# A change to a kernel

A Trainium2 kernel in Tile. Each change is traced through the code before it is run; then its result is given, and at the end why.

## The inputs

From the reference program:

~~~python
D_MODEL = 2048
BATCH = 1
SEQ = 256
DEPTH = 2
N_A_LAYERS = DEPTH // 2
N_B_LAYERS = DEPTH - N_A_LAYERS
MEM_LEN = 256
MEM_HEADS = 4
MEM_HEAD_DIM = 128
MEM_WIDTH = MEM_HEADS * MEM_HEAD_DIM
MIX_WIDTH = D_MODEL
POOL_WIDTH = MIX_WIDTH - MEM_WIDTH
POOL_WINDOWS = (2, 4, 8, 16)
N_POOL_GROUPS = len(POOL_WINDOWS)
POOL_GROUP = POOL_WIDTH // N_POOL_GROUPS
DIFF_HEAD_DIM = 64
DIFF_V_DIM = 2 * DIFF_HEAD_DIM
DIFF_HEADS = POOL_WIDTH // DIFF_V_DIM
DIFF_QK_WIDTH = DIFF_HEADS * DIFF_HEAD_DIM
DIFF_V_WIDTH = DIFF_HEADS * DIFF_V_DIM
KV_WIDTH = 2 * DIFF_QK_WIDTH + DIFF_V_WIDTH
ROPE_THETA = 500000.0
ROPE_DIM = DIFF_HEAD_DIM // 4
D_FF = 4 * D_MODEL
Q_BLOCK = 128
EPS = 1e-6
NEG_INF = -1e30
kernel_name = 'yoco_pool_diffattn_memory_hybrid'
_drawn_inputs = setup_inputs
def setup_inputs(seed: int = 0) -> dict:
    key = jax.random.key(seed)
    ks = jax.random.split(key, 20)
    f32 = jnp.float32
    def nrm(k, shape, scale):
        return jax.random.normal(k, shape, f32) * scale
    def gain(k, shape, noise=0.02):
        return 1.0 + noise * jax.random.normal(k, shape, f32)
    return {
        'x': nrm(ks[0], (BATCH, SEQ, D_MODEL), 1.0),
        'mem': nrm(ks[1], (BATCH, MEM_LEN, D_MODEL), 1.0),
        'mix_norm': gain(ks[2], (DEPTH, D_MODEL)),
        'w_in': nrm(ks[3], (DEPTH, D_MODEL, MIX_WIDTH), D_MODEL ** -0.5),
        'w_out': nrm(ks[4], (DEPTH, MIX_WIDTH, D_MODEL), 0.5 * MIX_WIDTH ** -0.5),
        'mem_norm': gain(ks[5], (DEPTH, D_MODEL)),
        'w_mem_kv': nrm(ks[6], (DEPTH, D_MODEL, 2 * MEM_WIDTH), D_MODEL ** -0.5),
        'mem_q_norm': gain(ks[7], (DEPTH, MEM_HEAD_DIM)),
        'mem_k_norm': gain(ks[8], (DEPTH, MEM_HEAD_DIM)),
        'ffn_norm': gain(ks[9], (DEPTH, D_MODEL)),
        'w_ff1': nrm(ks[10], (DEPTH, D_MODEL, D_FF), D_MODEL ** -0.5),
        'w_ff2': nrm(ks[11], (DEPTH, D_FF, D_MODEL), 0.5 * D_FF ** -0.5),
        'pool_w': nrm(ks[12], (N_A_LAYERS, N_POOL_GROUPS, POOL_GROUP, POOL_GROUP), POOL_GROUP ** -0.5),
        'pool_scale': gain(ks[13], (N_A_LAYERS, POOL_WIDTH), 0.1),
        'kv_norm': gain(ks[14], (D_MODEL,)),
        'w_kv': nrm(ks[15], (D_MODEL, KV_WIDTH), D_MODEL ** -0.5),
        'k_norm': gain(ks[16], (DIFF_HEAD_DIM,)),
        'q_norm': gain(ks[17], (N_B_LAYERS, DIFF_HEAD_DIM)),
        'diff_lambda': nrm(ks[18], (N_B_LAYERS, 4, DIFF_HEAD_DIM), 0.1),
        'subln_norm': gain(ks[19], (N_B_LAYERS, DIFF_V_DIM)),
    }
def setup_inputs(seed=0):
    import zlib
    import numpy as np
    out = dict(_drawn_inputs(seed))
    spreads = {}
    factors = {'mix_norm': 6.318,
     'mem_norm': 8.0,
     'mem_q_norm': 8.0,
     'mem_k_norm': 8.0,
     'ffn_norm': 3.539,
     'kv_norm': 8.0,
     'k_norm': 8.0,
     'q_norm': 8.0,
     'subln_norm': 8.0}
    for name, (base, spread) in spreads.items():
        noise = np.random.default_rng([zlib.crc32(name.encode()), seed]).standard_normal(out[name].shape)
        drawn = base * np.exp(spread * noise) if base else spread * noise
        out[name] = __import__('jax').numpy.asarray(drawn.astype(out[name].dtype))
    for name, factor in factors.items():
        out[name] = (out[name] * factor).astype(out[name].dtype)
    return out
~~~

## The kernel

This version passes the check below. Parts that the changes do not touch are left out, as marked.

~~~python
import math
from contextlib import ExitStack
import numpy as np
import concourse.bass as bass
import concourse.tile as tile
from concourse import mybir
from concourse._compat import with_exitstack
F32 = mybir.dt.float32
F32R = mybir.dt.float32r
BF16 = mybir.dt.bfloat16
AF = mybir.ActivationFunctionType
ALU = mybir.AluOpType
AX = mybir.AxisListType
PSUM = bass.MemoryType.PSUM
P = 128
T = 256
NK = 16
HEADS = 12
EPS = 1e-6
LAM_INIT = 0.8 - 0.6 * math.exp(-0.3)
NH = 725
NBLK = 5796
# ... lines 23 to 32 stand in the diff
    AHEAD = 4
    def __init__(self, nc, wst, wpool):
        self.nc, self.wst, self.wpool = nc, wst, wpool
        self.order = []
        self.pos = 0
        self.loaded = 0
        self.raw = {}
        self.split = {}
        self.done = 0
    def load(self, upto):
        while self.loaded < min(upto, NH):
            h = self.loaded
            n = min(1024, (NBLK - 8 * h) * P)
            t = self.wpool.tile([P, 1024], F32, tag="raw", bufs=3, name=f"raw{h}")
# ... lines 47 to 50 left out
            self.raw[h] = t
            self.loaded += 1
    def fill(self, q):
        nq = NBLK // 4
        while self.done < min(q + 1 + self.AHEAD, nq):
            i = self.done
            self.load(i // 2 + 3)
            src = self.raw[i // 2][:, (i % 2) * 512 : (i % 2) * 512 + 512]
            hi = self.wpool.tile([P, 512], F32R, tag="hi", bufs=5, name=f"hi{i}")
            lo = self.wpool.tile([P, 512], F32R, tag="lo", bufs=5, name=f"lo{i}")
            self.nc.scalar.copy(hi, src)
            self.nc.vector.tensor_sub(lo, src, hi.bitcast(F32))
            self.split[i] = (hi, lo)
            if i % 2:
                del self.raw[i // 2]
            self.done += 1
    def block(self, what):
        q, j = divmod(self.pos, 4)
        self.fill(q)
        self.order.append(what)
        self.pos += 1
        hi, lo = self.split[q]
        s = slice(j * P, j * P + P)
        if j == 3:
            del self.split[q]
        return hi[:, s], lo[:, s]
    def wide(self, what):
# ... lines 78 to 80 left out
        self.order.append(what)
# ... lines 82 to 84 left out
def trunk(ctx: ExitStack, tc: tile.TileContext, xT, memT, par, lam, cst, wst, yT):
    nc = tc.nc
    cp = ctx.enter_context(tc.tile_pool(name="cp", bufs=1))
    sp = ctx.enter_context(tc.tile_pool(name="sp", bufs=1))
    wp = ctx.enter_context(tc.tile_pool(name="wp", bufs=1))
    tp = ctx.enter_context(tc.tile_pool(name="tp", bufs=1))
# ... lines 91 to 96 stand in the diff
        pend.setdefault(now[0] + d, []).append(fn)
    def tick():
        now[0] += 1
        for fn in pend.pop(now[0], []):
            fn()
# ... lines 102 to 108 stand in the diff
    def stt(out, a, s, b, op0, op1, **kw):
        nc.vector.scalar_tensor_tensor(out=out, in0=a, scalar=s, in1=b, op0=op0, op1=op1, **kw)
    param = cp.tile([P, NPAR], F32, name="param")
    const = cp.tile([P, NCST], F32, name="const")
    lamt = cp.tile([P, NLAM], F32, name="lamt")
    memraw = sp.tile([P, NK, T], F32, tag="S1", name="memraw")
    resid = cp.tile([P, NK, T], F32, name="resid")
    nc.sync.dma_start(param, par)
# ... lines 117 to 121 left out
    feed.load(1)
    load_mem(1, 2)
    feed.load(2)
    load_mem(3, 2)
    feed.load(3)
    nc.sync.dma_start(const, cst)
# ... lines 128 to 144 stand in the diff
        l = vt("rs_l")
        nc.scalar.activation(l, mean, AF.Ln, bias=eps)
        h = vt("rs_h")
        nc.scalar.activation(h, l, AF.Exp, bias=lnc, scale=-0.5)
        t = vt("rs_t")
        nc.scalar.activation(t, h, AF.Square)
        t2 = vt("rs_t2")
        stt(t2, mean, EPS, t, ALU.add, ALU.mult)
# ... lines 153 to 159 stand in the diff
        nc.vector.tensor_mul(w[3], w[2], v)
        stt(out, w[3], 3.0 * CN * CN, w[1], ALU.subtract, ALU.mult, reverse0=True)
    def stat(name):
        return pp.tile([P, T], F32, tag="st", bufs=1, name=name)
    def split_gain(dst, src, g):
        nc.scalar.activation(dst[:, 0:T], src, AF.Copy, scale=g)
        stt(dst[:, T : 2 * T], src, g, dst[:, 0:T].bitcast(F32), ALU.mult, ALU.subtract)
    def split_plain(dst, src):
        nc.scalar.copy(dst[:, 0:T], src)
        nc.vector.tensor_sub(dst[:, T : 2 * T], src, dst[:, 0:T].bitcast(F32))
    def a_part(ps, w, l, n, ks, xs, first=True, last=True):
        for i, k in enumerate(ks):
            hi, lo = feed.block((w, l, k, n, 1))
            nc.tensor.matmul(ps, hi, xs[:, k, :], start=first and i == 0, stop=False)
            nc.tensor.matmul(
                ps[:, T : 2 * T], lo, xs[:, k, 0:T], start=False, stop=last and i == len(ks) - 1
            )
            if feed.pos % 4 == 0:
                tick()
    def c_tile(ps, w, l, n, ks, xs):
        for i, k in enumerate(ks):
            hi, lo = feed.block((w, l, k, n, 1))
            nc.tensor.matmul(ps[:, 0:T], hi, xs[:, k, 0:T], start=i == 0, stop=False)
            nc.tensor.matmul(ps[:, 0:T], hi, xs[:, k, T : 2 * T], start=False, stop=False)
            nc.tensor.matmul(ps[:, 0:T], lo, xs[:, k, 0:T], start=False, stop=i == len(ks) - 1)
            if feed.pos % 4 == 0:
                tick()
    def wide_step(ps, what, xs, k):
        hi, lo = feed.wide(what)
        for t in range(2):
            xh = xs[:, k, t * P : t * P + P]
            xl = xs[:, k, T + t * P : T + t * P + P]
            nc.tensor.matmul(ps[t], xl, hi, start=k == 0, stop=False)
            nc.tensor.matmul(ps[t], xh, hi, start=False, stop=False)
            nc.tensor.matmul(ps[t], xh, lo, start=False, stop=k == NK - 1)
        tick()
    def b_tile(ps, w, l, c, xs):
        for k in range(NK):
            wide_step(ps, (w, l, k, c, 4), xs, k)
    def rstd_from(name):
        st = stat("st_" + name)
        nc.tensor.matmul(st, ones_d, acc[name], start=True, stop=True)
# ... lines 202 to 227 stand in the diff
        nc.scalar.activation(q, src, AF.Copy, scale=gq)
        nc.scalar.activation(sq, src, AF.Square)
        y = tp.tile([P, 2], F32, tag="m2", bufs=12, name="mq_y")
        def stats():
# ... lines 232 to 238 stand in the diff
            nc.vector.tensor_mul(v2, st[:, 0:4].rearrange("p (a b) -> p a b", b=2)[:, :, 0], cols[1])
            nc.vector.tensor_scalar_add(v2, v2, EPS)
            rsqrt_cols(y, v2)
            nc.vector.tensor_mul(y, y, cols[0])
        def scores():
            s = pp.tile([P, 2, T], F32, tag="s", bufs=2, name="ms")
            for t in range(2):
                nc.tensor.matmul(s[:, t, :], q[:, t * P : t * P + P], k, start=True, stop=True)
            m = tp.tile([P, 2], F32, tag="m2", bufs=12, name="mm_max")
            nc.vector.tensor_reduce(out=m, in_=s, axis=AX.X, op=ALU.max, negate=True)
            nc.vector.tensor_mul(m, m, y)
            z = tp.tile([P, 2], F32, tag="m2", bufs=12, name="mm_sum")
            for t in range(2):
                nc.scalar.activation(
                    e[:, t, :], s[:, t, :], AF.Exp, bias=m[:, t : t + 1], scale=y[:, t : t + 1],
                    accum_out=z[:, t : t + 1],
                )
            zr = tp.tile([P, 2], F32, tag="m2", bufs=12, name="mm_rec")
# ... lines 257 to 259 left out
        def turn():
            t4 = pp.tile([P, 2, T], F32, tag="t", bufs=1, name="mt")
            for mb in range(2):
                for t in range(2):
                    nc.tensor.transpose(
                        t4[:, mb, t * P : t * P + P], e[:, t, mb * P : mb * P + P], ident
                    )
            nc.scalar.copy(pT, t4)
        def pv():
            o = pp.tile([P, T], F32, tag="o", bufs=1, name="mo")
            for mb in range(2):
                nc.tensor.matmul(o, v(mb), pT[:, mb, :], start=mb == 0, stop=mb == 1)
            nc.scalar.copy(out[:, 0:T], o)
            nc.vector.tensor_sub(out[:, T : 2 * T], o, out[:, 0:T].bitcast(F32))
        at(2, stats)
        at(3, scores)
        at(7, turn)
        at(9, pv)
    def mem_gain(l):
# ... lines 279 to 291 stand in the diff
            nc.gpsimd.tensor_mul(sq, src, src)
        nc.gpsimd.tensor_add(acc[key], acc[key], sq)
    def resid_add(ps, n):
        nc.vector.tensor_add(resid[:, n, :], resid[:, n, :], ps[:, 0:T])
        nc.vector.tensor_add(resid[:, n, :], resid[:, n, :], ps[:, T : 2 * T])
    def resid_done(n, splits):
        for dst, g in splits:
            split_gain(dst[:, n, :], resid[:, n, :], gcol(g + n))
        add_square("x", resid[:, n, :], n == 0)
    def ffn(l, xs, sz, last):
        zs = {}
        r = [None]
        def up(q):
            z = sp.tile([P, NK, 512], F32R, tag=sz[q % 2], name=f"z{l}_{q}")
            zs[q] = z
            for i in range(NK):
                ps = mmt("ff1")
                a_part(ps, "w_ff1", l, q * NK + i, range(NK), xs)
                if r[0] is None:
                    r[0] = rstd_from("x")
                c = vt("ff_c")
                nc.scalar.copy(c, ps[:, T : 2 * T])
                y = vt("ff_y")
                nc.vector.tensor_add(y, ps[:, 0:T], c)
                stt(y, y, 0.0, r[0], ALU.max, ALU.mult)
                z2 = vt("ff_z2")
                nc.scalar.activation(z2, y, AF.Square)
                nc.scalar.copy(z[:, i, 0:T], z2)
                nc.vector.tensor_sub(z[:, i, T : 2 * T], z2, z[:, i, 0:T].bitcast(F32))
        def down(q, done):
            z = zs.pop(q)
            for n in range(NK):
                ps = mmt("ff2")
                end = l == 1 and q == 3 and n == NK - 1
                for i in range(NK):
                    hi, lo = feed.block(("w_ff2", l, q * NK + i, n, 1))
                    a, b = i == 0, i == NK - 1
# ... lines 329 to 332 left out
                    else:
                        nc.tensor.matmul(ps, hi, z[:, i, :], start=a, stop=False)
                        nc.tensor.matmul(ps[:, T : 2 * T], lo, z[:, i, 0:T], start=False, stop=b)
                    if feed.pos % 4 == 0:
                        tick()
# ... lines 338 to 357 left out
    mk = big[:, 3264:4288].rearrange("p (h t) -> p h t", h=4)
# ... lines 359 to 364 left out
    mv = cp.tile([P, 2, 512], F32, name="mv")
    mems = sp.tile([P, NK, 512], F32R, tag="S0", name="mems0")
    xs = sp.tile([P, NK, 512], F32R, tag="S2", name="xs0")
    def mem_chunk(k):
        split_gain(mems[:, k, :], memraw[:, k, :], gcol(G_MEM + k))
        add_square("mem", memraw[:, k, :], k == 0)
    def x_chunk(k):
# ... lines 372 to 379 stand in the diff
        if k % 2 == 0 and k + 5 < NK:
            load_mem(k + 5, min(2, NK - k - 5))
        if k % 2 == 0:
# ... lines 383 to 410 stand in the diff
        mem_head(
            ps[:, 0:T], mqg0, x_c, mk[:, h, :], lambda mb, h=h: mv[:, mb, h * P : h * P + P],
            ebuf[h % 2], pTb, cat[:, 12 + h, :],
        )
    pooled = sp.tile([P, 12, 512], F32R, tag="S1", name="pooled")
    def group_u(g):
        up = ups[g % 2]
        for c in range(3):
            ps = mmt("u")
            c_tile(ps, "w_in", 0, 3 * g + c, range(NK), xs)
            nc.vector.tensor_mul(up[:, c, 16:], ps[:, 0:T], x_r[0])
# ... lines 422 to 424 left out
        for i in range(g + 1):
            d = 1 << i
            lo = 2 * d - 1
            nxt = sbs[i % 2]
            steps.append((nxt[:, :, lo:], cur[:, :, lo:], cur[:, :, lo - d : 272 - d]))
            cur = nxt
        for i, (o, a, b) in enumerate(steps):
            at(i + 1, lambda o=o, a=a, b=b: nc.vector.tensor_add(o, a, b))
        res = sbs[(g + 1) % 2][:, :, 16:]
        def mean():
            stt(res, cur[:, :, 16:], 1.0 / w, up[:, :, 16:], ALU.mult, ALU.subtract)
            inv = const[:, C_INV : C_INV + w].unsqueeze(1).to_broadcast([P, 3, w])
            nc.vector.tensor_mul(res[:, :, 0:w], cur[:, :, 16 : 16 + w], inv)
            nc.vector.tensor_sub(res[:, :, 0:w], res[:, :, 0:w], up[:, :, 16 : 16 + w])
        at(g + 2, mean)
        for c in range(3):
            at(g + 3 + c, lambda c=c: split_plain(pooled[:, 3 * g + c, :], res[:, c, :]))
    def group_w(g):
        for n in range(3):
            ps = pp.tile([P, 512], F32, tag="s", bufs=2, name="pw")
            for i in range(3):
                hi, lo = feed.block(("pool_w", g, i, n, 1))
                x_i = pooled[:, 3 * g + i, :]
                nc.tensor.matmul(ps[:, 0:T], hi, x_i[:, 0:T], start=i == 0, stop=False)
                nc.tensor.matmul(ps[:, 0:T], hi, x_i[:, T : 2 * T], start=False, stop=False)
                nc.tensor.matmul(ps[:, 0:T], lo, x_i[:, 0:T], start=False, stop=i == 2)
# ... lines 451 to 468 stand in the diff
    group_u(2)
    group_w(3)
    group_u(1)
    group_w(2)
    group_u(0)
    group_w(1)
    def last_group():
# ... lines 476 to 483 stand in the diff
    down(lambda n: resid_done(n, [(x_kv, G_KV), (x_mx, G_MIX + 16)]))
# ... lines 485 to 520 stand in the diff
        nc.sync.dma_start(t, memT[:, 4 * p : 4 * p + 4, :])
        for k in range(4):
            at(
                6 + 2 * k,
                lambda k=k: split_gain(mems1[:, 4 * p + k, :], t[:, k, :], gcol(G_MEM + 16 + 4 * p + k)),
# ... lines 526 to 542 stand in the diff
                vv[:, t, 512 * c : 512 * c + 512], ps[t], AF.Copy, scale=c1[0][:, t : t + 1]
            )
# ... lines 545 to 566 stand in the diff
        lt = vt("lt")
        nc.vector.tensor_mul(lt[:, 0:64], lp[:, 2 * i, :], lp[:, 2 * i + 1, :])
        nc.vector.tensor_reduce(out=ld[:, i : i + 1], in_=lt[:, 0:64], axis=AX.X, op=ALU.add)
    le = tp.tile([P, 2], F32, tag="m2", bufs=12, name="le")
    nc.scalar.activation(le, ld, AF.Exp)
    nlam = cp.tile([P, 1], F32, name="nlam")
    nc.vector.tensor_sub(nlam, le[:, 1:2], le[:, 0:1])
# ... lines 574 to 623 stand in the diff
            for m, q in enumerate((q1, q2)):
                kk = kT[hh : hh + 64, 6 * m + j, :]
                nc.tensor.matmul(s1[:, m, :], q[hh : hh + 64, P:T], kk, start=True, stop=False)
                nc.tensor.matmul(s1[:, m, P:T], idb, mkb, start=False, stop=True)
            for m, q in enumerate((q1, q2)):
                kk = kT[hh : hh + 64, 6 * m + j, 0:P]
                nc.tensor.matmul(s0[:, m, :], q[hh : hh + 64, 0:P], kk, start=True, stop=False)
                nc.tensor.matmul(s0[:, m, :], idb, mkb, start=False, stop=True)
            mx = tp.tile([P, 4], F32, tag="m4", bufs=6, name="mx")
            z = tp.tile([P, 4], F32, tag="m4", bufs=6, name="z")
            for i, t, s, e in ((0, 1, s1, e1), (2, 0, s0, e0)):
                mi = mx[:, i : i + 2]
                nc.vector.tensor_reduce(out=mi, in_=s, axis=AX.X, op=ALU.max, negate=True)
                nc.vector.tensor_mul(mi, mi, yh[:, t, :])
                for m in range(2):
                    nc.scalar.activation(
                        e[:, m, :], s[:, m, :], AF.Exp, bias=mx[:, i + m : i + m + 1],
                        scale=yh[:, t, m : m + 1], accum_out=z[:, i + m : i + m + 1],
                    )
            zr = tp.tile([P, 4], F32, tag="m4", bufs=6, name="zr")
            nc.vector.reciprocal(zr, z)
            zl = tp.tile([P, 2], F32, tag="m2", bufs=12, name="zl")
            nc.vector.tensor_scalar_mul(zl, zr.rearrange("p (i m) -> p i m", m=2)[:, :, 1], nlam)
            for i, e, dst in ((0, e1, a[:, P : P + T]), (1, e0, a[:, 0:P])):
                nc.vector.tensor_scalar_mul(e[:, 1, :], e[:, 1, :], zl[:, i : i + 1])
                stt(dst, e[:, 0, :], zr[:, 2 * i : 2 * i + 1], e[:, 1, :], ALU.mult, ALU.add)
        def turn():
            t3 = pp.tile([P, 384], F32, tag="t", bufs=1, name="dt")
            for i in range(3):
                nc.tensor.transpose(t3[:, i * P : i * P + P], a[:, i * P : i * P + P], ident)
            nc.scalar.copy(aT, t3)
        def pv():
            o = pp.tile([P, 2, P], F32, tag="o", bufs=1, name="do")
            hs = slice(h * P, h * P + P)
# ... lines 658 to 660 left out
            osb = tp.tile([P, 2, P], F32, tag="osb", bufs=2, name="osb")
            nc.vector.tensor_copy(osb, o)
            ss = tp.tile([P, 2], F32, tag="m2", bufs=12, name="o_ss")
            junk = vt("o_sq")
            for t in range(2):
                nc.scalar.activation(
                    junk[:, t * P : t * P + P], osb[:, t, :], AF.Square, accum_out=ss[:, t : t + 1]
                )
            v = tp.tile([P, 2], F32, tag="m2", bufs=12, name="o_v")
            nc.vector.tensor_scalar(
                out=v, in0=ss, scalar1=1.0 / P, scalar2=EPS, op0=ALU.mult, op1=ALU.add
            )
            yo = tp.tile([P, 2], F32, tag="m2", bufs=12, name="o_y")
            rsqrt_cols(yo, v)
            for t in range(2):
                nc.vector.tensor_scalar_mul(osb[:, t, :], osb[:, t, :], yo[:, t : t + 1])
            def back():
                f = pp.tile([P, T], F32, tag="st", bufs=1, name="o_t")
                for t in range(2):
                    nc.tensor.transpose(f[:, t * P : t * P + P], osb[:, t, :], ident)
                split_gain(cat1[:, h, :], f, gsub)
            at(4, back)
# ... lines 683 to 703 stand in the diff
        mem_head(
            ps[:, 0:T], mqg1, c1, mk1[:, h, :], lambda mb, h=h: mv1[:, mb, h * P : h * P + P],
# ... lines 706 to 712 stand in the diff
        queue.dma_start(yT[:, n, :], resid[:, n, :])
    down(store)
    assert feed.pos == NBLK, feed.pos
    return feed.order
def _constants():
    c = np.zeros((P, NCST), np.float32)
    c[:, C_ID : C_ID + P] = np.eye(P)
    c[:, C_MASK : C_MASK + P] = np.where(np.arange(P)[None, :] > np.arange(P)[:, None], -1e30, 0.0)
# ... lines 721 to 733 stand in the diff
    p = np.zeros((P, NPAR), np.float32)
    for l in range(2):
        p[:, G_MIX + 16 * l : G_MIX + 16 * l + 16] = a["mix_norm"][l].reshape(16, P).T
        p[:, G_MEM + 16 * l : G_MEM + 16 * l + 16] = a["mem_norm"][l].reshape(16, P).T
        p[:, G_FFN + 16 * l : G_FFN + 16 * l + 16] = a["ffn_norm"][l].reshape(16, P).T
        p[:, G_MQ + l] = a["mem_q_norm"][l]
# ... lines 740 to 751 stand in the diff
    import concourse.bacc as _bacc
    from concourse.bass_utils import run_bass_kernel_spmd as _run
    a = {k: np.asarray(v) for k, v in inputs.items()}
    def chunks(v):
        return np.ascontiguousarray(v.reshape(T, NK, P).transpose(2, 1, 0))
    arrays = {
        "in_x": chunks(a["x"][0]),
        "in_mem": chunks(a["mem"][0]),
        "in_par": _params(a),
        "in_lam": np.ascontiguousarray(np.broadcast_to(a["diff_lambda"][0].reshape(1, NLAM), (P, NLAM))),
# ... lines 762 to 764 left out
    args = [
        nc.dram_tensor(n, v.shape, mybir.dt.from_np(v.dtype), kind="ExternalInput").ap()
        for n, v in arrays.items()
    ]
    args.append(nc.dram_tensor("in_w", (NH, P, 1024), F32, kind="ExternalInput").ap())
    args.append(nc.dram_tensor("out_y", (P, NK, T), F32, kind="ExternalOutput").ap())
    with tile.TileContext(nc) as tc:
        order = trunk(tc, *args)
    w = np.zeros((NH, P, 1024), np.float32)
# ... lines 774 to 784 stand in the diff
    y = r.results[0]["out_y"]
    return np.ascontiguousarray(y.transpose(2, 1, 0)).reshape(1, T, NK * P)
~~~

## The check

Each version is built for the chip and then run in the instruction-level simulator with its race detector on. The run must end, and the outputs must be finite and agree with the reference within bounds. A version can fail by a data race, a semaphore race, a deadlock, NaN or inf, wrong values, a read of memory that it has not written, or a refusal by the build. The simulator fills memory that was never written with NaN and refuses most reads of bytes that still belong to an earlier tile. Tile gives a tile its slot at its first write; tiles of one tag take their slots in the order in which the code first writes them, while other ready work may be reordered; a deadlock over slots is found when the kernel is built. The race detector takes semaphore waits and drains, with what follows from them, as order. Queue order serves between TensorE's matmuls and transposes, except in the row-tile case below; on another engine it does not order a compute instruction's write after an earlier compute instruction's read, whatever the distance. It also counts as data races, when nothing orders them, two engines on one PSUM bank and 32-partition quadrant, reads included; two matmuls from different row tiles of one tiling mode into one bank and quadrant; and two Pool instructions in which different Q7 cores both read or both write the same 16 partitions, the cores being counted from each operand's start partition. A wait on an engine's compute instruction covers its earlier compute instructions. Most reads of SBUF or PSUM bytes last written under another tensor's name are refused, padding included.

## Change 1, to the kernel above

~~~diff
--- before.py
+++ after.py
@@ -23,10 +23,11 @@
 CN = 0.5 ** (1.0 / 3.0)
 LNC = math.log(CN)
 G_MIX, G_MEM, G_FFN, G_KV = 0, 32, 64, 96
-G_PS, G_MQ, G_MK, G_QN, G_KN, G_SUB = 112, 124, 126, 128, 130, 132
-NPAR = 133
-C_ID, C_MASK, C_COS, C_SIN, C_INV = 0, 128, 256, 512, 768
-NCST = 784
+G_PS, G_MQ, G_MK, G_QN, G_KN, G_SUB = 112, 124, 126, 128, 129, 130
+G_QR, G_KR = 131, 163
+NPAR = 195
+C_ID, C_MASK, C_COS, C_SIN, C_INV = 0, 128, 256, 288, 320
+NCST = 336
 NLAM = 256
 WIN = (2, 4, 8, 16)
 class Feed:
@@ -91,6 +92,7 @@
     pp = ctx.enter_context(tc.tile_pool(name="pp", bufs=1, space=PSUM))
     nc.scalar.preload_act_table_set("natural_log_exp_and_others")
     feed = Feed(nc, wst, wp)
+    acc = {}
     pend = {}
     now = [0]
     def at(d, fn):
@@ -102,7 +104,7 @@
     def flush():
         while pend:
             tick()
-    def vt(name, bufs=9):
+    def vt(name, bufs=8):
         return tp.tile([P, T], F32, tag="v", bufs=bufs, name=name)
     def mmt(name):
         return pp.tile([P, 512], F32, tag="mm", bufs=3, name=name)
@@ -128,17 +130,13 @@
     nc.sync.dma_start(lamt, lam)
     ident = const[:, C_ID : C_ID + P]
     ones_d = cp.tile([P, P], F32, name="ones_d")
-    ones_h = cp.tile([P, P], F32, name="ones_h")
-    ones_b = cp.tile([P, P], F32, name="ones_b")
+    ones_h = cp.tile([P, 2], F32, name="ones_h")
     eps = cp.tile([P, 1], F32, name="eps")
     lnc = cp.tile([P, 1], F32, name="lnc")
     nc.vector.memset(ones_d, 1.0 / 2048)
     nc.vector.memset(eps, EPS)
     nc.vector.memset(lnc, LNC)
     nc.gpsimd.memset(ones_h, 1.0 / 128)
-    nc.gpsimd.memset(ones_b, 0.0)
-    nc.gpsimd.memset(ones_b[0:64, 0:64], 1.0 / 64)
-    nc.gpsimd.memset(ones_b[64:128, 64:128], 1.0 / 64)
     def gcol(c):
         return param[:, c : c + 1]
     def rsqrt(out, mean):
@@ -153,7 +151,7 @@
         stt(out, t2, 3.0 * CN * CN, h, ALU.subtract, ALU.mult, reverse0=True)
     def rsqrt_cols(out, v):
         n = v.shape[-1]
-        w = [tp.tile([P, 8], F32, tag="w8", bufs=8, name="rc")[:, :n] for _ in range(4)]
+        w = [tp.tile([P, 16], F32, tag="w8", bufs=8, name="rc")[:, :n] for _ in range(4)]
         nc.scalar.activation(w[0], v, AF.Ln)
         nc.scalar.activation(w[1], w[0], AF.Exp, bias=lnc, scale=-0.5)
         nc.vector.tensor_mul(w[2], w[1], w[1])
@@ -202,26 +200,97 @@
         r = cp.tile([P, T], F32, tag="r_" + name, name="r_" + name)
         rsqrt(r, st)
         return r
-    def columns(name, bc):
-        t = pp.tile([P, 512], F32, tag="t", bufs=1, name="tc_" + name)
+    def columns(name):
+        st = stat("tc_" + name)
         for i in range(2):
-            nc.tensor.transpose(t[:, i * P : i * P + P], bc[:, i * P : i * P + P], ident)
+            nc.tensor.matmul(
+                st[:, 2 * i : 2 * i + 2], acc[name][:, i * P : i * P + P], ones_d[:, 0:2],
+                start=True, stop=True,
+            )
+        v = tp.tile([P, 2], F32, tag="m2", bufs=12, name="cv")
+        nc.vector.tensor_scalar_add(v, st[:, 0:4].rearrange("p (a b) -> p a b", b=2)[:, :, 0], EPS)
         col = cp.tile([P, 2], F32, tag="c_" + name, name="c_" + name)
-        nc.vector.tensor_copy(col, t.rearrange("p (a b) -> p a b", b=P)[:, 0:2, 0])
+        rsqrt_cols(col, v)
         col2 = cp.tile([P, 2], F32, tag="d_" + name, name="d_" + name)
         nc.vector.tensor_mul(col2, col, col)
         return col, col2
-    def mem_norm(src, r, gain, dst, lag=2):
-        nc.vector.tensor_mul(dst, src, r)
-        sq = vt("mn_sq")
-        nc.scalar.activation(sq, dst, AF.Square)
-        def stats():
-            st = stat("st_mn")
-            nc.tensor.matmul(st, ones_h, sq, start=True, stop=True)
-            y = vt("mn_y")
-            rsqrt(y, st)
-            stt(dst, dst, gain, y, ALU.mult, ALU.mult)
-        at(lag, stats)
+    def key_rows(ps, cols, d):
+        n = 512 // d
+        raw = tp.tile([P, 2, 512], F32, tag="rows", bufs=2, name="krow")
+        v = tp.tile([P, 2, n], F32, tag="w16", bufs=6, name="kv")
+        for t in range(2):
+            nc.scalar.activation(raw[:, t, :], ps[t], AF.Copy, scale=cols[0][:, t : t + 1])
+            sq = tp.tile([P, 512], F32, tag="rowsq", bufs=1, name="ksq")
+            nc.scalar.activation(sq, raw[:, t, :], AF.Square)
+            nc.vector.tensor_reduce(
+                out=v[:, t, :], in_=sq.rearrange("p (h d) -> p h d", d=d), axis=AX.X, op=ALU.add
+            )
+        v = v.rearrange("p t n -> p (t n)")
+        nc.vector.tensor_scalar(out=v, in0=v, scalar1=1.0 / d, scalar2=EPS, op0=ALU.mult, op1=ALU.add)
+        y = tp.tile([P, 2 * n], F32, tag="w16", bufs=6, name="ky")
+        rsqrt_cols(y, v)
+        for t in range(2):
+            rows = raw[:, t, :].rearrange("p (h d) -> p h d", d=d)
+            yb = y[:, t * n : t * n + n].unsqueeze(2).to_broadcast([P, n, d])
+            nc.vector.tensor_mul(rows, rows, yb)
+        return raw
+    def query_rows(ps, cols):
+        raw = tp.tile([P, 2, 512], F32, tag="rows", bufs=2, name="qrow")
+        v = tp.tile([P, 16], F32, tag="w16", bufs=6, name="qv")
+        for t in range(2):
+            nc.scalar.copy(raw[:, t, :], ps[t])
+            sq = tp.tile([P, 512], F32, tag="rowsq", bufs=1, name="qsq")
+            nc.scalar.activation(sq, raw[:, t, :], AF.Square, scale=0.125)
+            nc.vector.tensor_reduce(
+                out=v[:, 8 * t : 8 * t + 8], in_=sq.rearrange("p (h d) -> p h d", d=64),
+                axis=AX.X, op=ALU.add,
+            )
+            nc.vector.tensor_scalar(
+                out=v[:, 8 * t : 8 * t + 8], in0=v[:, 8 * t : 8 * t + 8],
+                scalar1=cols[1][:, t : t + 1], scalar2=EPS, op0=ALU.mult, op1=ALU.add,
+            )
+        return raw, v
+    def query_scale(v, cols):
+        y = tp.tile([P, 16], F32, tag="y16", bufs=3, name="qy")
+        rsqrt_cols(y, v)
+        for t in range(2):
+            nc.vector.tensor_scalar_mul(
+                y[:, 8 * t : 8 * t + 8], y[:, 8 * t : 8 * t + 8], cols[0][:, t : t + 1]
+            )
+        return y
+    def rope(raw, tabs):
+        for t in range(2):
+            rows = raw[:, t, :].rearrange("p (h d) -> p h d", d=64)
+            c, s = (x[:, 16 * t : 16 * t + 16].unsqueeze(1) for x in tabs)
+            a = tp.tile([P, 8, 16], F32, tag="rope_a", bufs=2, name="ra")
+            b = tp.tile([P, 8, 16], F32, tag="rope_b", bufs=2, name="rb")
+            nc.vector.tensor_mul(a, rows[:, :, 0:16], c.to_broadcast([P, 8, 16]))
+            nc.vector.tensor_mul(
+                b[:, :, 0:8], rows[:, :, 8:16], s[:, :, 0:8].to_broadcast([P, 8, 8])
+            )
+            nc.vector.tensor_mul(
+                b[:, :, 8:16], rows[:, :, 0:8], s[:, :, 8:16].to_broadcast([P, 8, 8])
+            )
+            nc.vector.tensor_add(rows[:, :, 0:16], a, b)
+    def rope_tables(g, name):
+        tabs = []
+        for i, c in enumerate((C_COS, C_SIN)):
+            t = cp.tile([P, 32], F32, name=f"{name}{i}")
+            gb = param[:, g + 16 * i : g + 16 * i + 16].unsqueeze(1).to_broadcast([P, 2, 16])
+            nc.vector.tensor_mul(
+                t.rearrange("p (a b) -> p a b", a=2),
+                const[:, c : c + 32].rearrange("p (a b) -> p a b", a=2), gb,
+            )
+            tabs.append(t)
+        return tabs
+    def turn_rows(raw, i, dst, g):
+        t4 = pp.tile([P, 2, T], F32, tag="t", bufs=1, name="tr")
+        for c in range(2):
+            for t in range(2):
+                nc.tensor.transpose(
+                    t4[:, c, t * P : t * P + P], raw[:, t, (i + c) * P : (i + c) * P + P], ident
+                )
+        nc.scalar.activation(dst, t4, AF.Copy, scale=g)
     def mem_head(src, gq, cols, k, v, e, pT, out):
         q = tp.tile([P, T], F32, tag="q", bufs=2, name="mq")
         sq = vt("mq_sq")
@@ -232,7 +301,7 @@
             st = stat("st_mq")
             for t in range(2):
                 nc.tensor.matmul(
-                    st[:, 2 * t : 2 * t + 2], sq[:, t * P : t * P + P], ones_h[:, 0:2],
+                    st[:, 2 * t : 2 * t + 2], sq[:, t * P : t * P + P], ones_h,
                     start=True, stop=True,
                 )
             v2 = tp.tile([P, 2], F32, tag="m2", bufs=12, name="mq_v")
@@ -279,13 +348,12 @@
         g = cp.tile([P, 1], F32, tag=f"mqg{l}", name=f"mqg{l}")
         nc.vector.tensor_scalar_mul(g, gcol(G_MQ + l), 128.0 ** -0.5)
         return g
-    acc = {}
     def add_square(key, src, first, act=False):
         if first:
             acc[key] = tp.tile([P, T], F32, tag="acc", bufs=2, name="acc")
             nc.gpsimd.tensor_mul(acc[key], src, src)
             return
-        sq = tp.tile([P, T], F32, tag="psq", bufs=3, name="psq")
+        sq = tp.tile([P, T], F32, tag="psq", bufs=2, name="psq")
         if act:
             nc.scalar.activation(sq, src, AF.Square)
         else:
@@ -372,8 +440,10 @@
         split_gain(xs[:, k, :], resid[:, k, :], gcol(G_MIX + k))
         add_square("x", resid[:, k, :], k == 0, act=True)
     mem_chunk(0)
-    kps = [mmt("mk0") for _ in range(3)] + [pp.tile([P, 512], F32, tag="o", bufs=1, name="mk0")]
+    kps = [mmt("mk0") for _ in range(2)]
     vps = [pp.tile([P, 512], F32, tag="s", bufs=2, name="mv0") for _ in range(2)]
+    mem_c = []
+    at(30, lambda: mem_c.extend(columns("mem")))
     for k in range(NK):
         if k + 1 < NK:
             mem_chunk(k + 1)
@@ -383,28 +453,20 @@
             load_x(k, 2)
         if k >= 4:
             x_chunk(k - 4)
-        if k == 14:
-            mem_r = rstd_from("mem")
-        for n in range(4):
-            hi, lo = feed.block(("w_mem_kv", 0, k, n, 1))
-            ps = kps[n][:, 0:T]
-            nc.tensor.matmul(ps, hi, mems[:, k, 0:T], start=k == 0, stop=False)
-            nc.tensor.matmul(ps, hi, mems[:, k, T : 2 * T], start=False, stop=False)
-            nc.tensor.matmul(ps, lo, mems[:, k, 0:T], start=False, stop=k == NK - 1)
-        tick()
+        wide_step(kps, ("w_mem_kv", 0, k, 0, 4), mems, k)
         wide_step(vps, ("w_mem_kv", 0, k, 1, 4), mems, k)
     for k in range(12, NK):
         x_chunk(k)
-    mem_c = columns("mem", mem_r)
-    for n in range(4):
-        mem_norm(kps[n][:, 0:T], mem_r, gcol(G_MK + 0), mk[:, n, :], 2 + n)
+    mrow = key_rows(kps, mem_c, P)
+    for i in range(2):
+        at(4 + i, lambda i=i: turn_rows(mrow, 2 * i, mk[:, 2 * i : 2 * i + 2, :], gcol(G_MK)))
     for t in range(2):
         nc.scalar.activation(mv[:, t, :], vps[t], AF.Copy, scale=mem_c[0][:, t : t + 1])
     cat = sp.tile([P, NK, 512], F32R, tag="S0", name="cat0")
     mqg0 = mem_gain(0)
     x_r, x_c = [], []
     at(3, lambda: x_r.append(rstd_from("x")))
-    at(5, lambda: x_c.extend(columns("x", x_r[0])))
+    at(4, lambda: x_c.extend(columns("x")))
     for h in range(4):
         ps = mmt("mq0")
         c_tile(ps, "w_in", 0, 12 + h, range(NK), xs)
@@ -451,18 +513,19 @@
                 if feed.pos % 4 == 0:
                     tick()
             split_gain(cat[:, 3 * g + n, :], ps[:, 0:T], gcol(G_PS + 3 * g + n))
-    def out_tiles(l, cat, ks, lead, fx, between):
+    def out_tiles(l, cat, lead, ks, fx, between):
         first = [mmt("wo") for _ in range(3)]
-        for n in range(3):
-            a_part(first[n], "w_out", l, n, ks[:lead], cat, last=False)
+        for i, part in enumerate(lead):
+            for n in range(3):
+                a_part(first[n], "w_out", l, n, part, cat, first=i == 0, last=False)
         between()
         for n in range(NK):
             if n < 3:
                 ps = first[n]
-                a_part(ps, "w_out", l, n, ks[lead:], cat, first=False)
+                a_part(ps, "w_out", l, n, ks, cat, first=False)
             else:
                 ps = mmt("wo")
-                a_part(ps, "w_out", l, n, ks, cat)
+                a_part(ps, "w_out", l, n, sum(lead, []) + ks, cat)
             resid_add(ps, n)
             resid_done(n, [(fx, G_FFN + 16 * l)])
     group_u(3)
@@ -476,8 +539,8 @@
         group_w(0)
         flush()
     fx = sp.tile([P, NK, 512], F32R, tag="S2", name="fx0")
-    order0 = [9, 10, 11, 6, 7, 8, 3, 4, 5, 12, 13, 14, 15, 0, 1, 2]
-    out_tiles(0, cat, order0, 13, fx, last_group)
+    lead0 = [9, 10, 11, 6, 7, 8, 3, 4, 5, 12, 13, 14, 15]
+    out_tiles(0, cat, [lead0], [0, 1, 2], fx, last_group)
     down = ffn(0, fx, ("S1", "S0"), False)
     x_kv = sp.tile([P, NK, 512], F32R, tag="S2", name="x_kv")
     x_mx = sp.tile([P, NK, 512], F32R, tag="S1", name="x_mx")
@@ -485,36 +548,6 @@
     kv = sp.tile([P, 6144], F32, tag="big", name="big1")
     kT = kv[:, 0:3072].rearrange("p (c t) -> p c t", c=12)
     vv = kv[:, 3072:6144].rearrange("p (a d) -> p a d", a=2)
-    def rope_tables(g, scale):
-        tabs = []
-        for i, c in enumerate((C_COS, C_SIN)):
-            t = cp.tile([P, T], F32, tag=f"rope{i}", name=f"rope{i}")
-            nc.vector.tensor_scalar(
-                out=t, in0=const[:, c : c + T], scalar1=gcol(g + i), scalar2=scale,
-                op0=ALU.mult, op1=ALU.mult,
-            )
-            tabs.append(t)
-        return tabs
-    swap = [i + 8 for i in range(8)] + list(range(8)) + list(range(16, 32))
-    def k_norm(src, r, tabs, dst, lag=2):
-        raw = tp.tile([P, T], F32, tag="raw2", bufs=3, name="qk_raw")
-        nc.vector.tensor_mul(raw, src, r)
-        sq = vt("qk_sq")
-        nc.scalar.activation(sq, raw, AF.Square)
-        sh = vt("qk_sh")
-        nc.vector.stream_shuffle(sh, raw, swap)
-        t1 = vt("qk_t1")
-        nc.gpsimd.tensor_mul(t1, raw, tabs[0])
-        nc.vector.tensor_mul(sh, sh, tabs[1])
-        t3 = vt("qk_t3")
-        nc.vector.tensor_add(t3, t1, sh)
-        def stats():
-            st = stat("st_qk")
-            nc.tensor.matmul(st, ones_b, sq, start=True, stop=True)
-            y = vt("qk_y")
-            rsqrt(y, st)
-            nc.vector.tensor_mul(dst, t3, y)
-        at(lag, stats)
     mems1 = sp.tile([P, NK, 512], F32R, tag="S0", name="mems1")
     def mem_again(p):
         t = wp.tile([P, 4, T], F32, tag="raw", bufs=3, name="memraw1")
@@ -526,17 +559,30 @@
             )
     for p in range(4):
         at(46 + 9 * p, lambda p=p: mem_again(p))
-    r1 = None
-    ktab = rope_tables(G_KN, 1.0)
-    for n in range(12):
-        ps = mmt("k1")
-        c_tile(ps, "w_kv", 0, n, range(NK), x_kv)
-        if r1 is None:
-            r1 = rstd_from("x")
-            c1 = columns("x", r1)
-        k_norm(ps[:, 0:T], r1, ktab, kT[:, n, :])
+    ktab = rope_tables(G_KR, "krope")
+    qtab = rope_tables(G_QR, "qrope")
+    qcol = cp.tile([P, 1], F32, name="qcol")
+    nc.vector.tensor_scalar_mul(qcol, gcol(G_QN), 0.125)
+    def pair_of_banks(c, name):
+        if c % 2:
+            return [pp.tile([P, 512], F32, tag="s", bufs=2, name=name) for _ in range(2)]
+        return [mmt(name) for _ in range(2)]
+    c1 = []
+    at(6, lambda: c1.extend(columns("x")))
     for c in range(3):
-        ps = [pp.tile([P, 512], F32, tag="s", bufs=2, name="v1") if c % 2 else mmt("v1") for _ in range(2)]
+        ps = pair_of_banks(c, "k1")
+        b_tile(ps, "w_kv", 0, c, x_kv)
+        rows = key_rows(ps, c1, 64)
+        rope(rows, ktab)
+        for i in range(2):
+            at(
+                6 + i,
+                lambda i=i, c=c, rows=rows: turn_rows(
+                    rows, 2 * i, kT[:, 4 * c + 2 * i : 4 * c + 2 * i + 2, :], gcol(G_KN)
+                ),
+            )
+    for c in range(3):
+        ps = pair_of_banks(c + 1, "v1")
         b_tile(ps, "w_kv", 0, 3 + c, x_kv)
         for t in range(2):
             nc.scalar.activation(
@@ -545,22 +591,27 @@
     att = sp.tile([P, 8192], F32, tag="S2", name="att")
     mk1 = att[:, 0:1024].rearrange("p (h t) -> p h t", h=4)
     mqg1 = mem_gain(1)
-    for n in range(4):
-        ps = mmt("mk1")
-        c_tile(ps, "w_mem_kv", 1, n, range(NK), mems1)
-        mem_norm(ps[:, 0:T], mem_r, gcol(G_MK + 1), mk1[:, n, :])
-    ps = [pp.tile([P, 512], F32, tag="s", bufs=2, name="mv1") for _ in range(2)]
+    ps = pair_of_banks(0, "mk1")
+    b_tile(ps, "w_mem_kv", 1, 0, mems1)
+    mrow1 = key_rows(ps, mem_c, P)
+    for i in range(2):
+        at(5 + i, lambda i=i: turn_rows(mrow1, 2 * i, mk1[:, 2 * i : 2 * i + 2, :], gcol(G_MK + 1)))
+    ps = pair_of_banks(1, "mv1")
     b_tile(ps, "w_mem_kv", 1, 1, mems1)
-    mv1 = att[:, 1024:2048].rearrange("p (a d) -> p a d", a=2)
+    mv1 = mv
     for t in range(2):
         nc.scalar.activation(mv1[:, t, :], ps[t], AF.Copy, scale=mem_c[0][:, t : t + 1])
-    e1b = [att[:, 2048 + i * 512 : 2560 + i * 512].rearrange("p (m t) -> p m t", m=2) for i in range(2)]
-    e0b = [att[:, 3072 + i * 256 : 3328 + i * 256].rearrange("p (m t) -> p m t", m=2) for i in range(2)]
-    ab = [att[:, 3584 + i * 384 : 3968 + i * 384] for i in range(2)]
-    aTb = [att[:, 4352 + i * 384 : 4736 + i * 384] for i in range(2)]
-    pT1 = att[:, 5120:5632].rearrange("p (a t) -> p a t", a=2)
-    qb = [att[:, 5632 + i * 256 : 5888 + i * 256] for i in range(6)]
-    em1 = [att[:, 7168 + i * 512 : 7680 + i * 512].rearrange("p (a t) -> p a t", a=2) for i in range(2)]
+    off = [1024]
+    def carve(n):
+        off[0] += n
+        return att[:, off[0] - n : off[0]]
+    e1b = [carve(512).rearrange("p (m t) -> p m t", m=2) for _ in range(2)]
+    e0b = [carve(256).rearrange("p (m t) -> p m t", m=2) for _ in range(2)]
+    ab = [carve(384) for _ in range(2)]
+    aTb = [carve(384) for _ in range(2)]
+    pT1 = carve(512).rearrange("p (a t) -> p a t", a=2)
+    qb = [carve(512).rearrange("p (m t) -> p m t", m=2) for _ in range(4)]
+    em1 = [carve(512).rearrange("p (a t) -> p a t", a=2) for _ in range(2)]
     lp = lamt.rearrange("p (a d) -> p a d", a=4)
     ld = tp.tile([P, 2], F32, tag="m2", bufs=12, name="ld")
     for i in range(2):
@@ -574,50 +625,16 @@
     nc.vector.tensor_scalar_add(nlam, nlam, -LAM_INIT)
     gsub = cp.tile([P, 1], F32, name="gsub")
     nc.vector.tensor_scalar_mul(gsub, gcol(G_SUB), 1.0 - LAM_INIT)
-    ones_p = cp.tile([P, 2], F32, name="ones_p")
-    nc.vector.tensor_copy(ones_p, ones_b[:, 0:P:64])
     idb = cp.tile([P, P], BF16, name="idb")
     nc.vector.tensor_copy(idb, ident)
     mkb = cp.tile([P, P], BF16, name="mkb")
     nc.vector.tensor_copy(mkb, const[:, C_MASK : C_MASK + P])
     cat1 = sp.tile([P, NK, 512], F32R, tag="S0", name="cat1")
-    def q_rope(src, dst, sq):
-        raw = tp.tile([P, T], F32, tag="raw2", bufs=3, name="q_raw")
-        nc.scalar.copy(raw, src)
-        nc.scalar.activation(sq, raw, AF.Square)
-        sh = vt("q_sh")
-        nc.vector.stream_shuffle(sh, raw, swap)
-        t1 = vt("q_t1")
-        nc.gpsimd.tensor_mul(t1, raw, qtab[0])
-        nc.vector.tensor_mul(sh, sh, qtab[1])
-        nc.vector.tensor_add(dst, t1, sh)
-    def pair_stats(sqs, y):
-        def go():
-            st = stat("st_q")
-            for t in range(2):
-                for m in range(2):
-                    c = 4 * t + 2 * m
-                    nc.tensor.matmul(
-                        st[:, c : c + 2], sqs[m][:, t * P : t * P + P], ones_p,
-                        start=True, stop=True,
-                    )
-            v = tp.tile([P, 8], F32, tag="w8", bufs=8, name="pv")
-            for t in range(2):
-                nc.vector.tensor_scalar(
-                    out=v[:, 4 * t : 4 * t + 4], in0=st[:, 4 * t : 4 * t + 4],
-                    scalar1=c1[1][:, t : t + 1], scalar2=EPS, op0=ALU.mult, op1=ALU.add,
-                )
-            rsqrt_cols(y, v)
-            for t in range(2):
-                nc.vector.tensor_scalar_mul(
-                    y[:, 4 * t : 4 * t + 4], y[:, 4 * t : 4 * t + 4], c1[0][:, t : t + 1]
-                )
-        return go
     def diff_head(h, q1, q2, y, lag):
         hh = (h % 2) * 64
         j = h // 2
         e1, e0, a, aT = e1b[h % 2], e0b[h % 2], ab[h % 2], aTb[h % 2]
-        yh = y.rearrange("p (t m h) -> p t m h", t=2, m=2)[:, :, :, h % 2]
+        yh = y.rearrange("p (t j m h) -> p t j m h", t=2, j=2, m=2)[:, :, j % 2, :, h % 2]
         def scores():
             s1 = pp.tile([P, 2, T], F32, tag="s", bufs=2, name="s1")
             s0 = pp.tile([P, 2, P], F32, tag="s", bufs=2, name="s0")
@@ -683,21 +700,18 @@
         at(lag, scores)
         at(lag + 4, turn)
         at(lag + 6, pv)
-    qtab = rope_tables(G_QN, 0.125)
-    for j in range(6):
-        qs, sqs = [], []
-        for m in range(2):
-            ps = mmt("q1")
-            c_tile(ps, "w_in", 1, 6 * m + j, range(NK), x_mx)
-            q = qb[(2 * j + m) % 6]
-            sq = tp.tile([P, T], F32, tag="qsq", bufs=3, name="qsq")
-            q_rope(ps[:, 0:T], q, sq)
-            qs.append(q)
-            sqs.append(sq)
-        y = tp.tile([P, 8], F32, tag="y8", bufs=3, name="y8")
-        at(1, pair_stats(sqs, y))
-        diff_head(2 * j, qs[0], qs[1], y, 3)
-        diff_head(2 * j + 1, qs[0], qs[1], y, 6)
+    for c in range(3):
+        ps = pair_of_banks(0, "q1")
+        b_tile(ps, "w_in_q", 1, c, x_mx)
+        rows, v = query_rows(ps, c1)
+        rope(rows, qtab)
+        y = query_scale(v, c1)
+        for i in range(2):
+            j = 2 * c + i
+            q = qb[j % 4]
+            at(3 + i, lambda i=i, q=q, rows=rows: turn_rows(rows, 2 * i, q, qcol))
+            for g in range(2):
+                diff_head(2 * j + g, q[:, 0, :], q[:, 1, :], y, 5 + (2 if c == 2 else 3) * (2 * i + g))
     for h in range(4):
         ps = mmt("mq1")
         c_tile(ps, "w_in", 1, 12 + h, range(NK), x_mx)
@@ -706,7 +720,7 @@
             em1[h % 2], pT1, cat1[:, 12 + h, :],
         )
     fx1 = sp.tile([P, NK, 512], F32R, tag="S1", name="fx1")
-    out_tiles(1, cat1, list(range(NK)), 12, fx1, flush)
+    out_tiles(1, cat1, [list(range(8)), list(range(8, 12))], list(range(12, 16)), fx1, flush)
     down = ffn(1, fx1, ("S2", "S0"), True)
     def store(n):
         queue = nc.sync if n >= 13 else nc.gpsimd
@@ -721,13 +735,11 @@
     pos = np.arange(T, dtype=np.float32)
     inv = np.float32(500000.0) ** (-(np.arange(8, dtype=np.float32) * np.float32(2.0)) / np.float32(16.0))
     ang = (pos[:, None] * inv[None, :].astype(np.float32)).astype(np.float32)
-    cos, sin = np.cos(ang).T, np.sin(ang).T
-    c[:, C_COS : C_COS + T] = 1.0
-    for b in (0, 64):
-        c[b : b + 8, C_COS : C_COS + T] = cos
-        c[b + 8 : b + 16, C_COS : C_COS + T] = cos
-        c[b : b + 8, C_SIN : C_SIN + T] = -sin
-        c[b + 8 : b + 16, C_SIN : C_SIN + T] = sin
+    cos, sin = np.cos(ang), np.sin(ang)
+    for t in range(2):
+        r = slice(t * P, t * P + P)
+        c[:, C_COS + 16 * t : C_COS + 16 * t + 16] = np.concatenate([cos[r], cos[r]], 1)
+        c[:, C_SIN + 16 * t : C_SIN + 16 * t + 16] = np.concatenate([-sin[r], sin[r]], 1)
     c[:, C_INV : C_INV + 16] = (1.0 / np.arange(1, 17)).astype(np.float32)
     return c
 def _params(a):
@@ -740,12 +752,11 @@
         p[:, G_MK + l] = a["mem_k_norm"][l]
     p[:, G_KV : G_KV + 16] = a["kv_norm"].reshape(16, P).T
     p[:, G_PS : G_PS + 12] = a["pool_scale"][0].reshape(12, P).T
-    turn = np.arange(64)
-    turn[0:8], turn[8:16] = np.arange(8, 16), np.arange(0, 8)
-    for c, g in ((G_QN, a["q_norm"][0]), (G_KN, a["k_norm"])):
+    for c, rows, g in ((G_QN, G_QR, a["q_norm"][0]), (G_KN, G_KR, a["k_norm"])):
         for b in (0, 64):
-            p[b : b + 64, c] = g
-            p[b : b + 64, c + 1] = g[turn]
+            p[b : b + 16, c] = 1.0
+            p[b + 16 : b + 64, c] = g[16:]
+        p[:, rows : rows + 32] = np.concatenate([g[0:16], g[8:16], g[0:8]])[None]
     p[:, G_SUB] = a["subln_norm"][0]
     return p
 def kernel(**inputs):
@@ -774,11 +785,14 @@
     mats = {n: a[n] for n in ("w_in", "w_out", "w_mem_kv", "w_ff1", "w_ff2")}
     mats["pool_w"] = a["pool_w"][0]
     mats["w_kv"] = a["w_kv"][None]
+    q = a["w_in"][:, :, :1536].reshape(2, 2048, 2, 3, 2, P)
+    mats["w_in_q"] = q.transpose(0, 1, 3, 4, 2, 5).reshape(2, 2048, 1536)
     pos = 0
     for name, l, k, n, width in order:
         h, b = divmod(pos, 8)
         s = width * P
-        w[h, :, b * P : b * P + s] = mats[name][l, k * P : k * P + P, n * s : n * s + s]
+        m = mats[name][l, k * P : k * P + P]
+        w[h, :, b * P : b * P + s] = m[:, n * s : n * s + s]
         pos += width
     arrays["in_w"] = w
     r = _run(nc, [arrays], core_ids=[0])
~~~

### Trace

1. Hunks in order.
- Constants: param columns move (G_QN 128, G_KN 129, G_SUB 130, G_QR 131, G_KR 163, NPAR 195). Const columns shrink (C_COS 256, C_SIN 288, C_INV 320, NCST 336).
- `acc` moves up; tag "v" drops to 8 slots; `ones_h` is [P,2]; `ones_b` goes; `rsqrt_cols` scratch becomes [P,16].
- `columns` now reduces `acc[name]` by matmul into tag "st".
- New: `key_rows`, `query_rows`, `query_scale`, `rope`, `turn_rows`; `rope_tables` is rewritten. New tags: rows, rowsq, w16, y16, rope_a, rope_b.
- "psq" drops to 2 slots. Memory keys use two "mm" banks and one wide step per k; `mem_c` is filled by `at(30, ...)`.
- `out_tiles` takes a list of lead parts.
- Layer 1: K, memory K and Q go through `b_tile`; `mv1 = mv`; `att` is carved by `carve`; `qb` holds four [P,2,T] buffers; lags change.
- Host: cos/sin by row, gains split, `w_in_q` permuted.

2. Layout constants. Gains: 131+32 = 163 and 163+32 = 195 = NPAR. Const: mask 128..255, cos 256..287, sin 288..319, inv 320..335. Nothing overlaps.

3. Is `mem_c` filled before use, and after the sum is complete? Each k gives two ticks, so tick 30 is the second one of k=14. `mem_chunk(15)` is called at the top of k=14, so `acc["mem"]` has all 16 squares by then. `key_rows(kps, mem_c, P)` comes after tick 32, when the list has two entries.

4. The `columns` matmul: lhsT is `acc[:, iP:iP+P]` [128,128] and rhs is `ones_d[:, 0:2]`, so the output is [128,2] at columns 0:2 and 2:4. Each has start=True. The Trainium skill's PSUM page says that such a matmul clears the bits of the bank, not the data; neither result is accumulated onto, so columns 0:2 survive. VectorE reads columns 0 and 2 and adds EPS, and `rsqrt_cols` with n=2 fits [P,16].

5. `key_rows`, d=128: n=4, v [P,2,4] flattens to 8 columns and y is 8 wide. With d=64 these are 16, exactly the scratch width. Every part of v is written by the two reductions. `rows*yb` is written in place over an identical pattern. All its VectorE operands are SBUF and start at partition 0, so the two-input quadrant hazard of VectorE does not arise.

6. Layer 0 keys. Turns are at ticks +4 and +5. The first `c_tile` gives four ticks, which cover `x_r` at 3 and `x_c` at 4. The scores of head 0 are at +7, after `mk` is written for all heads. `turn_rows` transposes block i+c for both token halves into `t4[:, c, ...]`, which fills a [P,2,256] bank, then writes `mk[:, 2i:2i+2, :]`. Head order holds.

7. Banks: mm 3, s 2, st 1, t 1, o 1 make 8, as before. `pair_of_banks`: K uses mm, s, mm; V uses s, mm, s; memory K mm; memory V s; Q mm three times. Q at c=1 needs two of three mm slots, and `query_rows` copies c=0 out without depending on anything later. The score tiles in "s" start after the mv1 activations have been written. No cycle appears.

8. Memory timing in layer 1. K takes 3×16 = 48 ticks and V 48. `mem_again(3)` fires at 73 with its last split at 85, and `b_tile(..., mems1)` starts at 96. `c1` fires at tick 6 and is first used after tick 16; `acc["x"]` was completed by `down`.

9. Rope arithmetic: cos table is cos·g[0:16]; sin table is (-sin)·g[8:16], then sin·g[0:8]. `b[0:8]` = x2·g2·(-sin) and `b[8:16]` = x1·g1·sin. The add to `rows[0:16]` follows both reads. The transposed gain column is 1.0 on dims 0..15 and g elsewhere, so the gain is applied once. Query: `qcol` would scale by 0.125, but do the rope dims get it as well? `qcol` multiplies the whole column, 1.0 entries included, so yes. The square uses scale 0.125, giving x²/64.

10. Query permutation: reshape gives (l,k,m,c,jj,P), and the transpose gives (l,k,c,jj,m,P). Chunk c holds blocks 2·jj+m. `turn_rows(rows, 2*i, q, qcol)` puts m=0,1 into q. y's eight columns per t are (jj,m,h), matching `"p (t j m h)"` at `j % 2`. Keys land at 4c+2i, i.e. block 6m+j unchanged. All agree with the old `6 * m + j`.

11. Reuse of carved buffers. Total: 1024 + 1024 + 512 + 768 + 768 + 512 + 2048 + 1024 = 7680 ≤ 8192. For c=0 scores are at 5, 8, 11, 14; head 0's turn is at 9, before head 2 rewrites `a`. For c=2 they are at 5, 7, 9, 11: head 8's turn and head 10's scores share tick 9. Head 8's closure was appended first, so the turn comes first. aT is read at 11 and rewritten at 13. `qb[0]`, filled at 3 for j=0, is refilled at 35 for j=4, long after its last scores at 8.

12. Last heads: head 11 scores at tick 43 after Q's start, pv 49, back 53. Memory Q ends at 64, so cat1 0..11 is written before `out_tiles`. The lead is 24+12 blocks, and chunks 12..15 are read after `flush`. The second part has first=False, so its sums accumulate.

13. `mv1 = mv`: same tile and name, last read in layer 0's `pv`; its rewrite is ordered by Tile's tracking. `big1` is first written at the K turns, when pooling is over.

14. Space, since the visible tiles total near 208 KiB. Additions in padded bytes: param 256, w8 256, rows 8192, rowsq 2048, w16 384, y16 192, rope_a/b 2048, qcol 32 = 13408. Removals: const 1792, ones_h 480, ones_b 512, r_mem 1024, rope tables net 1536, v 1024, psq 1024, raw2 3072, qsq 3072, y8 96, ones_p 32 = 13664. The net is 256 bytes less than the passing version, so it fits.

15. `rope_tables` makes `t = cp.tile([P, 32], F32, name=f"{name}{i}")` without a tag. Do four live tables share one slot? If the tag came from the Python variable `t`, `rope` would need both cos and sin from one slot and the build would deadlock. The explicit names krope0, krope1, qrope0, qrope1 are distinct, and an explicit name most plausibly stands in for the inferred one. No printed line proves it, so this stays as the residual doubt.

16. Tag "v" at 8: `rsqrt` takes four, ffn three, and a mem_head square is held two ticks. The old holders `t3` and `sh` are gone, so pressure falls. "rows" at 2: each is turned within seven ticks and the next is made 16 ticks later.

17. Weighing: layouts, ticks, banks and space close. The riskiest new access is `key_rows` reading `mem_c`, closed by tick 30 falling in k=14 after `mem_chunk(15)`. The untagged tables are the only place left for a deadlock. The forecast is a pass.

Verdict before the run: it passes the check (chance of passing: 85 in 100).

### Result

The version passed the check.

## Why change 1 passed

A near version read memory that it had not written, or went out of bounds:

~~~text
RuntimeError: Attempt to read data for sbuf tensor cat1_12543 (id: 2473) accessed memory that's potentially conflicting with
  - mems1_10846 (line 550, id: 2078)
~~~

From that version to this one:

~~~diff
--- before.py
+++ after.py
@@ -514,16 +514,17 @@
                     tick()
             split_gain(cat[:, 3 * g + n, :], ps[:, 0:T], gcol(G_PS + 3 * g + n))
-    def out_tiles(l, cat, ks, lead, fx, between):
+    def out_tiles(l, cat, lead, ks, fx, between):
         first = [mmt("wo") for _ in range(3)]
-        for n in range(3):
-            a_part(first[n], "w_out", l, n, ks[:lead], cat, last=False)
+        for i, part in enumerate(lead):
+            for n in range(3):
+                a_part(first[n], "w_out", l, n, part, cat, first=i == 0, last=False)
         between()
         for n in range(NK):
             if n < 3:
                 ps = first[n]
-                a_part(ps, "w_out", l, n, ks[lead:], cat, first=False)
+                a_part(ps, "w_out", l, n, ks, cat, first=False)
             else:
                 ps = mmt("wo")
-                a_part(ps, "w_out", l, n, ks, cat)
+                a_part(ps, "w_out", l, n, sum(lead, []) + ks, cat)
             resid_add(ps, n)
             resid_done(n, [(fx, G_FFN + 16 * l)])
@@ -539,6 +540,6 @@
         flush()
     fx = sp.tile([P, NK, 512], F32R, tag="S2", name="fx0")
-    order0 = [9, 10, 11, 6, 7, 8, 3, 4, 5, 12, 13, 14, 15, 0, 1, 2]
-    out_tiles(0, cat, order0, 13, fx, last_group)
+    lead0 = [9, 10, 11, 6, 7, 8, 3, 4, 5, 12, 13, 14, 15]
+    out_tiles(0, cat, [lead0], [0, 1, 2], fx, last_group)
     down = ffn(0, fx, ("S1", "S0"), False)
     x_kv = sp.tile([P, NK, 512], F32R, tag="S2", name="x_kv")
@@ -711,5 +712,5 @@
             at(3 + i, lambda i=i, q=q, rows=rows: turn_rows(rows, 2 * i, q, qcol))
             for g in range(2):
-                diff_head(2 * j + g, q[:, 0, :], q[:, 1, :], y, 5 + 3 * (2 * i + g))
+                diff_head(2 * j + g, q[:, 0, :], q[:, 1, :], y, 5 + (2 if c == 2 else 3) * (2 * i + g))
     for h in range(4):
         ps = mmt("mq1")
@@ -720,5 +721,5 @@
         )
     fx1 = sp.tile([P, NK, 512], F32R, tag="S1", name="fx1")
-    out_tiles(1, cat1, list(range(NK)), 12, fx1, flush)
+    out_tiles(1, cat1, [list(range(8)), list(range(8, 12))], list(range(12, 16)), fx1, flush)
     down = ffn(1, fx1, ("S2", "S0"), True)
     def store(n):
~~~

The tightest place for `cat1` is head 11's write of `cat1[:, 11, :]` against the first `w_out` reads. Call B the tick at which the last Q `b_tile` ends. The four memory-query tiles add 16 ticks, so `out_tiles` starts at B+16.

With `(2 if c == 2 else 3)`, head 11 has lag 11. Its `pv` is at 17 and `at(4, back)` fires at B+21. The call's `list(range(8))` comes first: 3×8 blocks are 6 ticks, so chunks 8 to 11 are read only after B+22. One tick is spare. Chunks 0 to 7 are ready, the last at B+8.

In the near version the lag was 14 and `back` came at B+24, while `ks[:lead]` read chunks 0 to 11 for n=0 within three ticks of B+16. The message says that a read of `cat1` met bytes of `mems1`, and both have tag "S0". It does not name the chunk; by the count chunk 10 (`back` at B+21) and chunk 11 are both late. By the count, head 11 would be late with the split alone (`back` at B+24, read after B+22) and with the shorter lag alone (`back` at B+21, read before B+19), so both edits are needed; neither was run alone.

The earlier passing kernel had lag 6 for head 11, with `back` at B+16, the last tick before `out_tiles` and two before chunk 11 is read. The deciding rule is the one behind the message: the simulator refuses most reads of bytes that are still another tile's. The tick counts come from the code.

On a chip. No chip run of this version is shown, and a pass in the simulator leaves that open.

The trace in hindsight. The forecast was right, but the deciding step, 12, closed the real risk on a false count. "Head 11 scores at tick 43 after Q's start, pv 49, back 53" takes 32 as the base; the third Q tile ends at 48, so they are 59, 65 and 69. Memory Q does end at 64, so "so cat1 0..11 is written before `out_tiles`" is false: `back` at 69 falls inside the lead, before tick 70. The step noted the 24+12 blocks but not that the split is what protects chunk 11.

Step 17 named `mem_c` as the riskiest access, where `cat1` has one tick to spare. Step 15 rested on a guess about explicit names; the pass settles that the build finds no deadlock there.

To carry over. When work deferred by ticks writes a tile that a later phase reads, count every write tick and first read tick from one common origin, the last head included, and check the order in which the consumer takes its chunks.
